# A change to a kernel

A Trainium2 kernel in Tile. Each change is traced through the code before it is run; then its result is given, and at the end why.

## The inputs

From the reference program:

~~~python
D_MODEL = 1024
BATCH = 1
SEQ = 512
DEPTH = 2
HEAD_DIM = 64
ATTN_Q_HEADS = D_MODEL // (2 * HEAD_DIM)
ATTN_KV_HEADS = max(1, ATTN_Q_HEADS // 4)
RET_HEADS = D_MODEL // (2 * HEAD_DIM)
ATTN_WIDTH = ATTN_Q_HEADS * HEAD_DIM
KV_WIDTH = ATTN_KV_HEADS * HEAD_DIM
RET_WIDTH = RET_HEADS * HEAD_DIM
MIX_WIDTH = ATTN_WIDTH + RET_WIDTH
IN_SPLITS = (ATTN_WIDTH,
             ATTN_WIDTH + KV_WIDTH,
             ATTN_WIDTH + 2 * KV_WIDTH,
             ATTN_WIDTH + 2 * KV_WIDTH + RET_WIDTH,
             ATTN_WIDTH + 2 * KV_WIDTH + 2 * RET_WIDTH,
             ATTN_WIDTH + 2 * KV_WIDTH + 3 * RET_WIDTH)
IN_WIDTH = ATTN_WIDTH + 2 * KV_WIDTH + 4 * RET_WIDTH
WINDOW = 128
ATTN_BLOCK = 128
RET_CHUNK = 128
ROPE_THETA = 10000.0
RET_THETA = 10000.0
D_FF = ((8 * D_MODEL // 3 + 127) // 128) * 128
LN_EPS = 1e-5
GN_EPS = 1e-6
DEEPNORM_ALPHA = (2 * DEPTH) ** 0.25
DEEPNORM_BETA = (8 * DEPTH) ** -0.25
DEPTH_2 = 1
N_META = 16
A_HEADS = 4
A_DK = 64
def setup_inputs(seed=0):
    out = dict(first_inputs(seed))
    for name, value in second_inputs(seed + 1).items():
        if name != "x":
            out[name + "_2"] = value
    return out
def setup_inputs(seed=0):
    import zlib
    import numpy as np
    out = dict(_drawn_inputs(seed))
    spreads = {}
    factors = {'attn_sinks': 8.0,
     'ffn1_norm_2': 4.47,
     'a_q_norm_2': 5.986,
     'a_k_norm_2': 6.563,
     'a_subln_2': 7.926,
     'b_kv_norm_2': 8.0,
     'b_q_norm_2': 8.0,
     'ffn2_norm_2': 8.0}
    for name, (base, spread) in spreads.items():
        noise = np.random.default_rng([zlib.crc32(name.encode()), seed]).standard_normal(out[name].shape)
        drawn = base * np.exp(spread * noise) if base else spread * noise
        out[name] = __import__('jax').numpy.asarray(drawn.astype(out[name].dtype))
    for name, factor in factors.items():
        out[name] = (out[name] * factor).astype(out[name].dtype)
    return out
~~~

## The kernel

This version passes the check below. Parts that the changes do not touch are left out, as marked.

~~~python
import math
from collections import deque
from contextlib import ExitStack
import numpy as np
import concourse.bass as bass
import concourse.tile as tile
from concourse import mybir
from concourse._compat import with_exitstack
F32 = mybir.dt.float32
F32R = mybir.dt.float32r
I32 = mybir.dt.int32
AF = mybir.ActivationFunctionType
OP = mybir.AluOpType
PSUM = bass.MemoryType.PSUM
ALPHA = 4.0 ** 0.25
NPT = 6
SIDE = 2
SP = 2
# ... lines 19 to 24 stand in the diff
def beside(c):
    if c == 1:
        return [[], [0, 1, 2, 3], [4, 5, 6, 7], []], 4
    if c == len(CHUNKS) - 1:
        return [[], [], [], [0, 1]], 2
    return [[2 * j, 2 * j + 1] for j in range(4)], 2
def stepped(c, j):
    return c > 1 or j > 0
NEG = -1.0e30
GROUPS = ("T", "V", "more", "K1", "ya", "ic")
TAKEN = -3.0e38
class Step:
    def __init__(self, part, heavy, run, after, ready, frees):
        self.part, self.heavy, self.run, self.after, self.ready, self.frees = part, heavy, run, after, ready, frees
        self.issued, self.end = False, 0.0
class Weights:
    RAW = 4
    def __init__(self, nc, pool, kinds, src, plan, scalar, lo_engines):
        self.nc, self.pool, self.src = nc, pool, src
        self.plan, self.scalar, self.lo_engines = plan, scalar, lo_engines
        self.parts, r = [], 0
        for k in kinds:
            if k == "S0":
                pair, r = (r, r + 1), r + 2
            if k == "W":
                self.parts.append((k, (r,)))
                r += 1
            else:
                self.parts.append((k, pair))
        self.n_raw = r
        self.raw, self.arrives, self.spent, self.user = {}, {}, set(), {}
        for i, (k, rs) in enumerate(self.parts):
            for x in rs:
                self.user[x] = i
        self.ready, self.pending, self.chain = {}, [], {}
        self.n_dma = self.n_prep = self.n_get = 0
        self.free = deque(("own", f"w{i}") for i in range(4))
        self.lent, self.used = set(), {}
        self.fence = self.scr = None
        self.scr_last = []
    def lend(self, group, *tiles):
        self.lent.add(group)
        for t in tiles:
            if isinstance(t, tuple):
                self.free.append((group, t))
# ... lines 70 to 86 left out
        w = self.pool.tile([128, 1024], F32, name="wraw", tag="wraw", bufs=self.RAW)
# ... lines 88 to 100 left out
    def _add(self, part, heavy, run, after=(), ready=0.0, frees=()):
# ... lines 102 to 104 left out
    def pump(self, n=1, force=False):
        for _ in range(n):
# ... lines 107 to 115 left out
            soon = self.plan.t["P"] + SB
# ... lines 117 to 128 left out
    def _begin(self, i, kind, rs, slot):
# ... lines 130 to 140 left out
        at = max(self.arrives[r] for r in rs)
        raw = [self.raw.get(r) for r in rs]
        ch = self.chain
        def split(src, n, after=(), frees=(), ready=0.0):
            h = self._add(i, False, lambda: self.scalar.activation(hi[:, :n], src, AF.Copy), after, ready)
            return self._add(i, True, lambda e: e.tensor_sub(lo[:, :n], src, hi[:, :n]), [h], 0.0, frees)
        if kind == "W":
            split(raw[0], 1024, (), rs, at)
        elif kind == "S0":
            ch["lo"] = split(raw[0], 1024, (), (), at)
        elif kind == "SA":
            a, b = raw
            scr = self.scr
            one = self._add(i, True, lambda e: e.tensor_sub(scr[:, 512:], a[:, :512], b[:, :512]), self.scr_last, at)
            two = self._add(i, True, lambda e: e.tensor_add(b[:, :512], b[:, :512], b[:, 512:]), [one], at)
# ... lines 156 to 166 left out
    def advance(self, upto=-1):
        t = self.plan.t
        more = True
        while more:
            more = False
            for s in self.pending:
# ... lines 173 to 176 left out
                if not must and ready > t["P"]:
# ... lines 178 to 180 left out
                if s.heavy:
                    on_v = max(t["V"], t["L"]) + 1.1 < max(t["G"], t["L"]) + 2.3
                    if not must and far and t["V" if on_v else "G"] > t["P"] + LB:
                        continue
                elif not must and far and t["S"] > t["P"] + SB:
# ... lines 186 to 215 left out
        slot, hi, lo = self.ready.pop(i)
# ... lines 217 to 226 left out
class Job:
    def __init__(self, steps=None, kind="light", ready=0.0, rank=1):
        self.steps, self.kind, self.ready, self.rank, self.cond = steps, kind, ready, rank, None
        self.end = {}
class Plan:
# ... lines 232 to 236 left out
        self.used, self.before, self.slots, self.psum = {}, {}, {}, set()
# ... lines 238 to 273 left out
    def op(self, e, us, writes, reads, shared=False):
        start = max(self.t[e], self.t["L"]) if shared else self.t[e]
        spans = []
        for ap, w in [(a, True) for a in writes] + [(a, False) for a in reads]:
# ... lines 278 to 284 left out
            for q0, q1, d0, d1, end, ew, ee in self.used.get(name, ()):
                if (w or ew) and q0 < p0 + pn and p0 < q1 and d0 < c1 and c0 < d1:
                    if ee != e:
                        start = max(start, end + self.LAG)
                    elif e != "P" and ew and not w:
# ... lines 290 to 300 left out
class Room:
    owner = {}
    def __init__(self, plan, pool, words, name, n):
        self.plan, self.pool, self.words, self.name = plan, pool, words, name
# ... lines 305 to 315 left out
    def take(self, shape, dtype):
        now = self.plan.t["P"]
# ... lines 318 to 335 left out
    def __init__(self, plan, pool, psum=False):
        self.plan, self.pool, self.psum = plan, pool, psum
# ... lines 338 to 343 left out
class Engine:
    def __init__(self, plan, key, engine):
        self.plan, self.key, self.engine = plan, key, engine
    def __getattr__(self, name):
        f = getattr(self.engine, name)
        def call(*args, **kw):
# ... lines 350 to 360 left out
            for a in writes[-1:] if self.key == "P" else writes + reads:
# ... lines 362 to 365 left out
            if self.key == "P":
# ... lines 367 to 375 left out
def build(ctx, tc, t, out, stop=None, dbg=None):
    nc = tc.nc
    ctx.enter_context(tc.manual_schedule())
    plan = Plan()
    V, S, G, PE = (Engine(plan, k, e) for k, e in zip("VSGP", (nc.vector, nc.scalar, nc.gpsimd, nc.tensor)))
    const = Pool(plan, ctx.enter_context(tc.tile_pool(name="const", bufs=1)))
    main = Pool(plan, ctx.enter_context(tc.tile_pool(name="main", bufs=1)))
    wpool = Pool(plan, ctx.enter_context(tc.tile_pool(name="weights", bufs=1)))
    ps = Pool(plan, ctx.enter_context(tc.tile_pool(name="ps", bufs=1, space=PSUM)), True)
    accs, ss, ms = Room(plan, ps, 512, "acc", 4), Room(plan, ps, 512, "s", 2), Room(plan, ps, 512, "m", 2)
    tmps, smalls = Room(plan, main, 528, "tmp", 7), Room(plan, main, 16, "small", 9)
    def want(room, *shapes, spare=0):
        n = len(shapes)
        while True:
            if room.count() < n + spare:
                yield lambda: room.count() >= n + spare
                continue
            at = room.when(n)
            if at <= plan.t["P"] + 0.2:
                break
            yield at
        r = [room.take(u, F32) for u in shapes]
        return r[0] if n == 1 else r
    def have(room, shape=(128, 512), dtype=F32):
        while True:
            until(lambda: room.count() > 0)
            at, now = room.when(1), plan.t["P"]
            if at <= now + 0.2:
                break
            if not run_due():
                idle(min([at] + [due(j) for j in eligible() if due(j) > now]))
        return room.take(shape, dtype)
# ... lines 408 to 415 left out
    B, C = Ctx(), Ctx()
    B.x, B.h = ("xh", "xl"), ("Qa", "Qb")
    C.zo = 16
    def newx(tags):
        return [main.tile([128, 8, 528], F32R, name="x", tag=g) for g in tags]
    X = newx(B.x)
# ... lines 422 to 445 left out
    def split_x(k, half):
        yield there[k, half]
        c = slice(256 * half, 256 * half + 256)
        z = Z[:, k, 16 + c.start:16 + c.stop]
        S.activation(X[0][:, k, c], z, AF.Copy)
        yield
        either(256).tensor_sub(X[1][:, k, c], z, X[0][:, k, c])
    def load_rest():
# ... lines 454 to 457 left out
        nc.gpsimd.dma_start(Z[:, :, 0:16], t["meta"])
# ... lines 459 to 464 left out
    B.jobs, B.lanes, B.side, B.norm = [], 2, 1, {}
    def spawn(steps, kind="light", rank=1):
        job = Job(steps, kind, max(plan.cur.end.values(), default=0.0) + plan.LAG, rank)
        B.jobs.append(job)
        return job
    def eligible():
        pick = []
        for kind, lanes in (("light", 99), ("heavy", B.lanes), ("side", B.side), ("slow", 1)):
            pick += sorted((j for j in B.jobs if j.kind == kind), key=lambda j: j.rank)[:lanes]
        return [j for j in pick if j.cond is None or j.cond()]
    def step(job):
        job.cond, job.end = None, {}
        last, plan.cur = plan.cur, job
        k = next(job.steps, False)
        plan.cur = last
        if k is False:
            B.jobs.remove(job)
# ... lines 482 to 489 left out
    def due(j):
        at = j.ready
        if j.kind == "slow":
            at = max(at, plan.t["V"] - SLOW)
        if j.rank > 1:
            at = max(at, plan.t["V"] - BACK, plan.t["S"] - BACK)
        return at
    def run_due():
        ran = False
        while True:
            for j in eligible():
                if due(j) <= plan.t["P"]:
# ... lines 502 to 510 left out
    def idle(upto):
        n = int((upto - plan.t["P"]) * WARM / 0.118)
        rooms = [r for r in (ms, ss, accs) if r.open and r._at(r.open[0]) <= plan.t["P"]]
# ... lines 514 to 519 left out
        plan.t["P"] = max(plan.t["P"], upto)
    def until(done):
        while not done():
            W.advance()
            W.pump()
            if not run_due() and not done():
                idle(min(due(j) for j in eligible()))
    def drain():
        until(lambda: not B.jobs)
# ... lines 529 to 542 left out
    class Norm:
        def __init__(self, kind, halves, g=None, b=None, rms=None, xo=0):
            self.kind, self.halves, self.g, self.b, self.rms, self.xo = kind, halves, g, b, rms, xo
            self.zo = C.zo
# ... lines 547 to 552 left out
        def less(self, m):
            if self.kind == "rms" or self.c is None:
                return False
            self.full.add(m)
            until(lambda: self.shift not in B.jobs)
            return True
        def _acc(self, m, h):
# ... lines 560 to 562 left out
            if self.kind != "rms" and m not in self.full:
                yield lambda: self.shift not in B.jobs
                either(n).tensor_sub(z, z, self.c[:, c0:c1])
                yield
            if self.kind == "both":
                q = yield from want(tmps, (128, n))
# ... lines 569 to 585 left out
            q = self.s2[:, c0:c1] if first else (yield from want(tmps, (128, n)))
            S.activation(q, z, AF.Square)
            if self.kind != "rms":
# ... lines 589 to 605 left out
        def z(self, m, *halves):
            if self.s2 is None:
                if self.kind == "both":
                    self.s2 = have(ss, (128, 4, 8))
                elif self.kind == "ln":
                    lt = main.tile([128, 2, 528], F32, name="lt", tag="V")
                    self.s1, self.s2 = lt[:, 0], lt[:, 1]
                else:
                    self.s2 = have(tmps, (128, 528))
            if self.kind != "rms" and m == 0 and self.c is None:
                self.wait = list(halves)
                return
            if self.kind != "rms" and self.c is None:
                self.c = have(tmps, (128, 512), F32R)
                self.shift = spawn(self.first_mean(), rank=0)
                for h in self.wait:
                    spawn(self._acc(0, h), rank=1 + h)
            for h in halves:
                spawn(self._acc(m, h), rank=1 + h)
        def toks(self, half):
            c0, c1 = self.halves[half]
            return [(c, min(128, c1 - c)) for c in range(c0, c1, 128)]
        def stats(self, half):
            tk = self.toks(half)
# ... lines 630 to 634 left out
            if self.kind == "both":
                S1, S1g, S1b, S2, S2g = (self.s2[:, 2 * half:2 * half + 2, j] for j in (0, 1, 2, 4, 5))
# ... lines 637 to 639 left out
                for i, (c, w) in enumerate(tk):
                    for j, u in sums:
                        PE.matmul(p[:w, j, i, 0:2], u[:, c:c + w], ones, start=True, stop=True)
                S1, S2 = (p[:, j, 0:nt, 0] for j in range(2))
            if self.kind == "rms":
                if short < 128:
                    V.memset(v, 1.0)
                V.tensor_scalar(v[:, :full], S2[:, :full], 1.0 / 1024, 1e-6, op0=OP.mult, op1=OP.add)
                if full < nt:
                    V.tensor_scalar(v[:short, full:], S2[:short, full:], 1.0 / 1024, 1e-6, op0=OP.mult, op1=OP.add)
            else:
                mu = st[:, 5]
                V.tensor_scalar(mu, S1, 1.0 / 1024, None, op0=OP.mult)
                V.tensor_mul(a, mu, mu)
                V.scalar_tensor_tensor(v, S2, 1.0 / 1024, a, op0=OP.mult, op1=OP.subtract)
                V.tensor_scalar(v, v, 1e-5, None, op0=OP.add)
            rsqrt(v, nt, out=r)
            if self.kind != "rms":
                yield
                V.tensor_mul(mr, r, mu)
            if self.kind == "both":
                q, b, u = st[:, 6], st[:, 7], st[:, 8]
                V.tensor_mul(q, mu, S1g)
                V.scalar_tensor_tensor(q, q, -2.0, S2g, op0=OP.mult, op1=OP.add)
                V.scalar_tensor_tensor(q, a, tot[:, 0:1], q, op0=OP.mult, op1=OP.add)
                V.scalar_tensor_tensor(b, mu, tot[:, 1:2], S1b, op0=OP.mult, op1=OP.add)
                V.tensor_mul(u, r, q)
                V.scalar_tensor_tensor(u, b, 2.0, u, op0=OP.mult, op1=OP.add)
                V.tensor_mul(u, u, r)
                V.tensor_scalar(u, u, 1.0 / 1024, tot[:, 2:3], op0=OP.mult, op1=OP.add)
                rsqrt(u, nt, out=R)
            if self.kind != "both":
                drop(p)
            self.st = r, mr, R
        def bcast(self, half):
            c0, c1 = self.halves[half]
            n = c1 - c0
            rows = self.st[:{"rms": 1, "ln": 2, "both": 3}[self.kind]]
            ps_ = yield from want(ms, *[(128, 512)] * ((len(rows) + 1) // 2))
            if len(rows) < 3:
                ps_ = [ps_]
            for k, r in enumerate(rows):
                for i, (c, w) in enumerate(self.toks(half)):
                    o = (k % 2) * n + c - c0
                    PE.matmul(ps_[k // 2][:, o:o + w], r[:w, i:i + 1].to_broadcast([w, 128]), identf[:w, :w],
# ... lines 685 to 691 stand in the diff
            z = self.zs(k, half)
            y = z
            if self.kind != "rms":
                V.tensor_mul(z, z, p[0])
                V.tensor_sub(z, z, p[1])
                yield
                S.activation(z, z, AF.Identity, scale=self.g[:, k:k + 1], bias=self.b[:, k:k + 1])
            if self.kind != "ln":
                yield
                y = yield from want(tmps, (128, n))
                V.scalar_tensor_tensor(y, z, self.rms[:, k:k + 1], p[-1], op0=OP.mult, op1=OP.mult)
                yield
            d = slice(c0 + self.xo, c1 + self.xo)
            S.activation(x[0][:, k, d], y, AF.Copy)
            yield
            either(n).tensor_sub(x[1][:, k, d], y, x[0][:, k, d])
            if self.kind != "ln":
                drop(y)
            self.done[half].add(k)
            if len(self.done[half]) == 8:
                drop(*self.banks[half])
        def run(self, half, x):
            yield lambda: self.taken[half] == 8
            if self.taken == [8, 8] and self.c is not None:
                drop(self.c)
                self.c = None
            yield from self.stats(half)
            if half == 1 and self.kind != "ln":
                drop(self.s2)
# ... lines 721 to 728 stand in the diff
        z = Z[:, m, C.zo + c0:C.zo + c1]
        if first and C.alpha is not None:
            V.scalar_tensor_tensor(z, z, C.alpha, p[:, :c1 - c0], op0=OP.mult, op1=OP.add)
        else:
            V.tensor_add(z, z, p[:, :c1 - c0])
        drop(p)
    def project(kind, kts, act, whole, first, norm=None, x=None, early=(), more=0, tail=3, hold=None, sink=None):
        n = len(kts)
        def mult(p, w, i, c0, c1, stop):
            mm3(p[:, :c1 - c0], (w[0][:, i], w[1][:, i]), act(kts[i], c0, c1), i == 0, stop)
        def run(m, w, c0, c1):
            p = have(accs)
            less = norm is not None and norm.less(m)
            for i in range(n):
                mult(p, w, i, c0, c1, i == n - 1 and not less)
                tick()
            if less:
                PE.matmul(p[:, :c1 - c0], minus[:, 0:1].to_broadcast([128, 128]), norm.c[:, c0:c1], start=False, stop=True)
            into_z(m, c0, c1, p, first)
            if sink is not None:
                sink(m, c0, c1)
        split = 8 - tail if norm is not None else 8
        m0 = 0
        later = []
        if early:
            m0 = 4 + more
            c0, c1 = whole[0]
            ws = [W.get(kind, (n, 128)) for _ in range(4)]
            hold(0)
            pp = [have(accs) for _ in range(4)]
            for ei, es in enumerate(early):
                if ei == len(early) - 1:
                    for _ in range(more):
                        hold(-1)
                        ws.append(W.get(kind, (n, 128)))
                        pp.append(have(ss))
                        for e in early[:-1]:
                            for i in e:
                                mult(pp[-1], ws[-1], i, c0, c1, False)
                                tick()
                    drain()
                elif ei:
                    hold(ei)
                for m in range(len(ws)):
                    for i in es:
# ... lines 774 to 797 left out
        spawn(norm.run(0, x), rank=0)
        B.norm = {h: (lambda k, h=h: k in norm.done[h]) for h in range(2)}
        def rest():
            yield lambda: 0 in norm.pr
            for m in later:
                norm.z(m, 1)
                yield plan.t["P"] + 0.7
# ... lines 805 to 809 left out
        spawn(norm.run(1, x), rank=0)
    class Turned:
# ... lines 812 to 814 left out
        def work(self, k, x, source, halves):
# ... lines 816 to 818 left out
            if source == "Z":
                y = [Z[:, i, C.zo + c0:C.zo + c2] for i in (k, k + 4)]
            else:
                y = yield from want(tmps, (128, c2 - c0), (128, c2 - c0))
                for i in range(2):
                    either(2 * n).tensor_add(y[i], x[0][:, k + 4 * i, c0:c2], x[1][:, k + 4 * i, c0:c2])
                yield
            t = yield from want(tmps, (128, 2, n))
            (b11, b12), (b21, b22) = ((u[:, :n], u[:, n:]) for u in y)
            for i in range(2):
                if i == 0:
                    either(n).tensor_sub(t[:, 0], b12, b11)
                    yield
                    either(n).tensor_sub(t[:, 1], b22, t[:, 0])
                else:
                    either(n).tensor_sub(t[:, 0], b22, b12)
                    either(n).tensor_sub(t[:, 1], t[:, 1], b21)
                yield
                for u in range(2):
                    S.activation(self.t[1 + 2 * i + u][0][:, k], t[:, u], AF.Copy)
                yield
                for u in range(2):
                    either(n).tensor_sub(self.t[1 + 2 * i + u][1][:, k], t[:, u], self.t[1 + 2 * i + u][0][:, k])
            drop(t)
            if source != "Z":
                drop(*y)
    def parts_of(a, n):
        f = a.shape[1]
        return ([a[:, i:i + 4 * n].rearrange("p (a b) -> p a b", a=4) for i in range(0, f - 4 * n + 1, 4 * n)],
                [a[:, i:i + 1024] for i in range(0, f - 1023, 1024)])
    def turned1(n):
        k1, ya = (blk.tile([128, 2048], F32R, name="turned", tag=g) for g in ("K1", "ya"))
        s0, s1, y0 = (blk.tile([128, 1024], F32R, name="turned", tag=g) for g in ("sg0", "sg1", "yr0"))
        pt = main.tile([128, 3072], F32R, name="turned", tag="pt")
        (a, p), (b, q), (c, r) = (parts_of(u, n) for u in (k1, ya, pt))
        return Turned([(a[0], a[1]), (b[0], b[1])], [(c[0], c[1]), tuple(parts_of(u, n)[0][0] for u in (s0, s1))],
                      [tuple(p), tuple(q), tuple(r[:2]), (s0, s1)], [(r[2], y0)],
                      blk.tile([128, 1024], F32, name="sums", tag="decay"))
    def turned2(n):
        va = blk.tile([128, 16 * n], F32R, name="turned", tag="va")
        ic = blk.tile([128, 8 * n], F32R, name="turned", tag="ic")
        pt = main.tile([128, 8 * n], F32R, name="turned", tag="pt")
        (a, p), (b, q), (c, r) = (parts_of(u, n) for u in (va, ic, pt))
        return Turned([(a[0], a[1]), (a[2], a[3])], [(b[0], b[1]), (c[0], c[1])],
                      [tuple(p[:2]), tuple(p[2:4]), tuple(q[:2]), tuple(r[:2])], [],
                      blk.tile([128, 1024], F32, name="sums", tag="tb"))
    def ffn(halves, x, norm, newx, turned, source, sink=None, first=((0, 1, 2, 3),)):
        whole = [(halves[0][0], halves[-1][1])]
        if whole[0][1] > 512:
            whole = halves
        n = halves[0][1] - halves[0][0]
        T = turned(n)
        W.take_back(*GROUPS)
        assert W.idle(*GROUPS)
        W.scr = T.scr
        W.lend("more", *T.more)
        gates, H = {}, {}
        def finish(m, dst, s, h, c0, c1):
            S.activation(dst[:, 0, m, c0:c1], h, AF.Copy)
            yield
            either(c1 - c0).tensor_sub(dst[:, 1, m, c0:c1], h, dst[:, 0, m, c0:c1])
            drop(h)
        def gate(i, dst, pa, pu, c0, c1):
            n = c1 - c0
            s, h = yield from want(tmps, (128, n), (128, n))
            S.activation(s, pa[:, :n], AF.Silu)
            drop(pa)
            yield
            V.scalar_tensor_tensor(h, s, 0.5, pu[:, :n], op0=OP.mult, op1=OP.mult)
            drop(pu, s)
            yield
            yield from finish(i, dst, s, h, c0, c1)
        def mult_x(p, w, k, c0, c1):
            mm3(p[:, :c1 - c0], (w[0][:, k], w[1][:, k]), (x[0][:, k, c0:c1], x[1][:, k, c0:c1]), k == 0, k == 7)
            tick()
        def up(m, i, dst, ws, c0, c1):
            pp = []
            for j in range(2):
                if j == len(ws):
                    ws.append(W.get("W", (8, 128)))
                p = have(accs)
                for k in range(8):
                    mult_x(p, ws[j], k, c0, c1)
                pp.append(p)
            gates.setdefault(m, []).append(spawn(gate(i, dst, *pp, c0, c1)))
        def first_ups(features, dst):
            ws, pp = [], {}
            accs.also = [ss]
            for half, groups in ((0, first), (1, [[0, 1], [2, 3]])):
                c0, c1 = halves[half]
                for group in groups:
                    for j in group:
                        if j == len(ws):
                            ws.append(W.get("W", (8, 128)))
                        pp[j] = have(accs)
                    for k in range(8):
                        normed(half, k)
                        for j in group:
                            mult_x(pp[j], ws[j], k, c0, c1)
                    for j in group:
                        if j % 2:
# ... lines 920 to 922 left out
                            if half:
# ... lines 924 to 926 left out
        def block(k0, half):
            c0, c1 = halves[half]
            return [u[:, k0:k0 + 4, c0:c1] for u in x]
        def seven(m, i, dst, beside):
            b11, b12, b21, b22 = block(0, 0), block(0, 1), block(4, 0), block(4, 1)
            (c0, _), (_, c2) = halves
            s, u, q = (have(tmps, (128, 2, n)) for _ in range(3))
# ... lines 934 to 938 left out
            def then(f, *after):
                def steps():
                    yield lambda: not any(j in B.jobs for j in after)
                    f()
                return spawn(steps(), rank=0)
# ... lines 944 to 950 left out
            pa = have(accs)
# ... lines 952 to 954 left out
            pb = have(accs)
            mult(pb, w1, 0, T.t[2], True)
            j2 = then(over(q[:, 0], s[:, 0], pb, OP.add), j1)
            until(lambda: j1 not in B.jobs)
# ... lines 959 to 964 left out
            pc = have(accs)
# ... lines 966 to 969 left out
            pd = have(accs)
# ... lines 971 to 973 left out
            pe = have(accs)
# ... lines 975 to 977 left out
            until(lambda: j5 not in B.jobs)
# ... lines 979 to 981 left out
            def rest():
# ... lines 983 to 987 left out
                yield lambda: j3 not in B.jobs and j6 not in B.jobs
# ... lines 989 to 993 left out
            gates[m] = [spawn(rest(), rank=0)]
            next(beside)
            W.pump(4)
        def ready(c):
            until(lambda: not any(j in B.jobs for m in CHUNKS[c] for j in gates.get(m, ())))
        def down(p, w, w0, c, c0, c1, start, stop):
            for i in range(len(CHUNKS[c])):
                mm3(p[:, :c1 - c0], (w[0][:, w0 + i], w[1][:, w0 + i]),
                    (H[c][:, 0, i, c0:c1], H[c][:, 1, i, c0:c1]), start and i == 0, stop and i == len(CHUNKS[c]) - 1)
                tick()
        def downs(c, ms, per):
            w = None
            for i, m in enumerate(ms):
                if i == 0:
                    ready(c)
                    w = W.get("W", (8, 128))
                if i == (len(ms) + 1) // 2:
                    yield
                for c0, c1 in whole:
                    p = have(accs)
                    down(p, w, i * len(CHUNKS[c]), c, c0, c1, True, True)
                    into_z(m, c0, c1, p, c == 0)
            if w is not None:
                W.done(w)
            while True:
                yield
        jobs = [spawn(T.work(k, x, source, halves), rank=2) for k in range(4)]
        last = len(CHUNKS) - 1
        for c, features in enumerate(CHUNKS):
            if c == last:
                W.take_back("V")
            H[c] = dst = main.tile([128, 2, 4, 528], F32R, name="H", tag=B.h[c % 2])
            if c == 0:
                first_ups(features, dst)
                continue
            runs, per = beside(c)
            for j, m in enumerate(features):
                run = downs(c - 1, runs[j], per)
                if stepped(c, j):
                    if jobs:
                        until(lambda: not any(u in B.jobs for u in jobs))
                        jobs = []
                        accs.also = [ss, ms]
                        W.lend("V", main.tile([128, 1, 2, 1024], F32R, name="lent", tag="V"))
                    seven(m, j, dst, run)
                else:
                    ws = []
                    for c0, c1 in whole:
                        up(m, j, dst, ws, c0, c1)
                    W.done(*ws)
                    W.pump(4)
        accs.also = []
        W.fence = W.after(7) if norm is not None else None
        W.lend("T", *T.spare)
        ready(last)
        ws = {}
        def final(m, c0, c1):
            if m < 2:
                if 0 not in ws:
                    ws[0] = W.get("W", (8, 128))
            elif m not in ws:
                ws[m] = W.get("W", (8, 128))
            p = have(accs)
            less = norm is not None and norm.less(m)
            if m < 2:
                down(p, ws[0], 4 * m, last, c0, c1, True, not less)
            else:
                down(p, ws[m], 0, last - 1, c0, c1, True, False)
                down(p, ws[m], 4, last, c0, c1, False, not less)
            if less:
                PE.matmul(p[:, :c1 - c0], minus[:, 0:1].to_broadcast([128, 128]), norm.c[:, c0:c1], start=False, stop=True)
            into_z(m, c0, c1, p, False)
            if sink is not None:
                sink(m, c0, c1)
        for m in range(2):
            for c0, c1 in whole:
                final(m, c0, c1)
            if norm is not None:
                norm.z(m, 0, 1)
        W.done(ws[0])
        if norm is None:
            for m in range(2, 8):
                final(m, *whole[0])
                W.done(ws[m])
            return
        for m in range(2, 8):
            final(m, *norm.halves[0])
            norm.z(m, 0)
        spawn(norm.run(0, newx), rank=0)
        B.norm = {h: (lambda k, h=h: k in norm.done[h]) for h in range(2)}
        for m in range(2, 8):
            final(m, *norm.halves[1])
            norm.z(m, 1)
            W.done(ws[m])
        spawn(norm.run(1, newx), rank=0)
    h1 = [(0, 256), (256, 512)]
    def cut(a):
        return lambda k, c0, c1: (a[0][:, k, c0:c1], a[1][:, k, c0:c1])
    def lnparams(l, i):
        o = (l * 3 + i) * 16
        return lnp[:, o:o + 8], lnp[:, o + 8:o + 16]
    def dump():
        drain()
        nc.sync.dma_start(dbg, Z)
    def tok_group(kpu, ncols, nu, x, toks, passes, evac, before=None, halves=False):
        ws = [None] * nu
        for pi, ts in enumerate(passes):
            pp = {i: have(accs) for i in ts}
# ... lines 1102 to 1143 left out
        B.pt = main.tile([128, NPT // 2, 2, 512], F32R, name="pt", tag="pt")
        B.pts = list(range(NPT // 2))
        B.pz = [0, 1]
# ... lines 1147 to 1154 left out
    def rotated(p, kind, i, nh, dst, scale, flag, key, v=None):
        a, b = yield from want(tmps, (128, nh, 64), (128, nh, 64))
# ... lines 1157 to 1178 left out
    def mixer1(l, x, norm):
# ... lines 1180 to 1195 left out
        B.attn, B.lanes = 0, 3
        def attn(n, g):
# ... lines 1198 to 1205 left out
            es = yield from want(tmps, (128, 2, 256), (128, 2, 256), spare=SP)
            sk = sink[:, l, 4 * g:4 * g + 4]
            for hp in range(2):
# ... lines 1209 to 1219 left out
                if hp == 0:
                    yield "P"
# ... lines 1222 to 1272 left out
        def retention(hf, RT, vv, sg):
# ... lines 1274 to 1279 left out
            def part(h, pi, order):
# ... lines 1281 to 1287 left out
                u = yield from want(tmps, (128, 512), spare=SP)
# ... lines 1289 to 1324 left out
                if h % 2 == 0:
                    st["ot"] = yield from want(tmps, (128, 512))
# ... lines 1327 to 1333 left out
        def group_norm(hf, pr, ot, sg):
            sm = yield from want(smalls, (128, 16))
            mu, v = sm[:, 0:8], sm[:, 8:16]
            d, q = yield from want(tmps, (128, 8, 64), (128, 8, 64))
# ... lines 1338 to 1343 left out
            V.tensor_reduce(mu, pv, axis=mybir.AxisListType.X, op=OP.add)
# ... lines 1345 to 1350 left out
            V.tensor_reduce(v, q, axis=mybir.AxisListType.X, op=OP.add)
# ... lines 1352 to 1387 left out
        tok_group(2, 512, 4, x, tok1, all4, R1[1], before=lambda: until(lambda: "attn" in ready))
        tok_group(2, 512, 4, x, tok1, all4, R1[2], before=lambda: until(lambda: ("pv", 0) in ready))
# ... lines 1390 to 1397 left out
        B.x, B.h = B.h, B.x
        X = newx(B.x)
        def hold(i):
            if i:
                until(lambda: (("y", 3 + i) if i > 0 else ("pv", 1)) in ready)
                return
            until(lambda: all(("y", f) in ready for f in range(4)))
            W.lend("ya", blk.tile([128, 1, 2, 1024], F32R, name="lent", tag="ya"))
        W.fence = W.after(8)
        project("W", list(range(8)), cut(Y), [(0, 512)], True, norm, X, early=[[0, 1, 2, 3], [4], [5], [6], [7]],
                more=MORE, tail=TAIL, hold=hold)
        return X
# ... lines 1410 to 1413 left out
    def bias_prep():
        yield plan.t["P"] + 60.0
        rb, oneh, vrs = yield from want(tmps, (33, 8), (33, 384), (8, 384))
        V.memset(rb, 1.0)
        nc.gpsimd.dma_start(rb[:32], t["relb"])
        nc.gpsimd.dma_start(oneh, t["onehot"])
        yield plan.t["P"] + 10.0
        p = yield from want(ms, (128, 512))
        PE.matmul(p[:8, :384], rb, oneh, start=True, stop=True)
        V.tensor_copy(vrs, p[:8, :384])
        drop(p, rb, oneh)
        yield
        nc.gpsimd.dma_start(vr1, vrs)
        drop(vrs)
        nc.gpsimd.dma_start(vr.rearrange("p h x -> p (h x)"),
                            bass.AP(tensor=vr1.tensor, offset=vr1.offset, ap=[[0, 128], [1, 3072]]))
    vr1 = dram.tile([8, 384], F32, name="vr1")
    vr = dram.tile([128, 8, 384], F32, name="vr")
    def both_prep():
        g, b = lnparams(1, 2)
        u = yield from want(tmps, (128, 8, 4))
        V.memset(u, 0.0)
        V.memset(wts[:, :, 0:4:3], 1.0)
        V.tensor_mul(wts[:, :, 1], g, g)
        V.tensor_mul(wts[:, :, 2], g, b)
        V.tensor_copy(u[:, :, 0:2], wts[:, :, 1:3])
        V.tensor_mul(u[:, :, 2], b, b)
        yield
        p = yield from want(ss, (128, 512))
        for m in range(8):
            PE.matmul(p[:, 0:4], ones[:, 0:1].to_broadcast([128, 128]), u[:, m], start=m == 0, stop=m == 7)
        V.tensor_scalar(tot[:, 0:1], p[:, 0:1], 1.0, None, op0=OP.mult)
        V.tensor_scalar(tot[:, 1:2], p[:, 1:2], -1.0, None, op0=OP.mult)
        V.tensor_scalar(tot[:, 2:3], p[:, 2:3], 1.0 / 1024, 1e-6, op0=OP.mult, op1=OP.add)
        drop(p, u)
    def meta_stats():
        q, v = yield from want(tmps, (128, 8, 16), (128, 16))
        S.activation(q, Z[:, :, 0:16], AF.Square)
        yield
        V.tensor_reduce(v, q.rearrange("p k t -> p t k"), axis=mybir.AxisListType.X, op=OP.add)
        yield
        p = yield from want(ss, (128, 512))
        PE.matmul(p[:16, 0:2], v, ones, start=True, stop=True)
        w = q[:16, 0, 0:1]
        V.tensor_scalar(w, p[:16, 0:1], 1.0 / 1024, 1e-6, op0=OP.mult, op1=OP.add)
        r = rsqrt(w, 1, 16, q[:16, 0, 1:2])
        yield
        PE.matmul(p[:, 16:32], r.to_broadcast([16, 128]), identf[:16, :16], start=True, stop=True)
# ... lines 1462 to 1471 stand in the diff
    tot = main.tile([128, 3], F32, name="tot")
    C.alpha = ALPHA
    h2 = [(0, 264), (264, 528)]
    splits = {(k, h): spawn(split_x(k, h), rank=h) for h in range(2) for k in range(8)}
    B.norm = {h: (lambda k, h=h: splits[k, h] not in B.jobs) for h in range(2)}
    spawn(load_rest())
    for l in range(2):
        ffn(h1, X, Norm("ln", h1, *lnparams(l, 0)), X0 := newx(B.x), turned1, "Z",
            first=((0, 1, 2, 3),) if l else ((0,), (1,), (2,), (3,)))
        X = X0
        if l == 0:
            spawn(bias_prep())
        if stop == f"ffn{l}":
            return show(Z)
        X = mixer1(l, X, Norm("ln", h1, *lnparams(l, 1)))
        if stop == f"mix{l}":
            return show(Z)
        X0 = newx(B.x)
        if l == 0:
            ffn(h1, X, Norm("ln", h1, *lnparams(l, 2)), X0, turned1, "Z")
            X = X0
            if stop == f"two{l}":
# ... lines 1494 to 1507 stand in the diff
    blk = Pool(plan, ctx.enter_context(tc.tile_pool(name="block2", bufs=1)))
    gains = blk.tile([128, 7], F32, name="gains")
    gq = blk.tile([128, 4], F32, name="gq")
    ga_q, ga_k, g_sub, g_kv, g_lat = gq[:, 0:1], gains[:, 1:2], gq[:, 1:2], gains[:, 3:5], gq[:, 2:4]
    far = blk.tile([128, 8], F32, name="far")
    lam = blk.tile([128, 4], F32, name="lam")
    neg_lam = lam[:, 3:4]
    tri = blk.tile([128, 128], F32, name="tri")
    def prep2():
        yield plan.t["P"] + 30.0
        nc.gpsimd.dma_start(gains, t["gains"])
        nc.gpsimd.dma_start(tri, t["tri"])
        nc.gpsimd.dma_start(far, bass.AP(tensor=t["relb"].tensor, offset=t["relb"].offset + 31 * 8,
                                         ap=[[0, 128], [1, 8]]))
        lv = yield from want(tmps, (128, 4, 64))
        nc.gpsimd.dma_start(lv, bass.AP(tensor=t["lamv"].tensor, offset=t["lamv"].offset,
                                        ap=[[0, 128], [64, 4], [1, 64]]))
        yield plan.t["P"] + 10.0
        V.tensor_scalar(gq[:, 0:1], gains[:, 0:1], 0.125, None, op0=OP.mult)
        V.tensor_scalar(gq[:, 1:2], gains[:, 2:3], 0.8, None, op0=OP.mult)
        V.tensor_scalar(gq[:, 2:4], gains[:, 5:7], 1.0 / 16, None, op0=OP.mult)
        V.tensor_mul(lv[:, 0], lv[:, 0], lv[:, 1])
        V.tensor_mul(lv[:, 2], lv[:, 2], lv[:, 3])
        V.tensor_reduce(lam[:, 0:2], lv[:, 0:4:2], axis=mybir.AxisListType.X, op=OP.add)
        drop(lv)
        yield
        S.activation(lam[:, 0:2], lam[:, 0:2], AF.Exp)
        yield
        V.tensor_sub(lam[:, 2:3], lam[:, 1:2], lam[:, 0:1])
        V.tensor_scalar(lam[:, 3:4], lam[:, 2:3], -0.2, None, op0=OP.add)
    def bias_table(h0):
        tb = blk.tile([128, 4, 256], F32, name="tb", tag="tb")
        nc.gpsimd.dma_start(tb, bass.AP(tensor=vr.tensor, offset=vr.offset + h0 * 384 + 127,
                                        ap=[[8 * 384 - 1, 128], [384, 4], [1, 256]]))
        return tb
    def width(n):
        return 144 + 128 * n
    def pieces(n):
        return [(0, width(n))] if n < 3 else [(0, 272), (272, 528)]
    def regions(n):
        w = width(n)
        return ([(0, w - 256, None)] if w > 256 else []) + [(max(0, w - 256), w, max(0, 256 - w))]
    tokp = [(128 * i, 128) for i in range(4)] + [(512, 16)]
    tokq = [(16 + 128 * i, 128) for i in range(4)]
    def mixer2(x, norm):
# ... lines 1553 to 1556 left out
        B.lanes, B.side = 3, SIDE
# ... lines 1558 to 1578 left out
        iwT = have(tmps, (8, 512))
# ... lines 1580 to 1593 left out
        pp = [have(accs) for _ in range(4)]
# ... lines 1595 to 1603 left out
        for j in range(5):
# ... lines 1605 to 1607 left out
            p = have(accs)
# ... lines 1609 to 1616 left out
        def index_weights():
            yield lambda: not any(j in B.jobs for j in evs)
# ... lines 1619 to 1626 left out
        def index(n):
# ... lines 1628 to 1642 left out
            for h in range(8):
                e = yield from want(tmps, (128, w), spare=SP)
# ... lines 1645 to 1654 left out
                yield "P"
# ... lines 1656 to 1673 left out
        def indexed():
            until(lambda: all(("idx", n) in ready for n in range(4)))
        def ev_norm(dst, g, key, rows):
            def steps(i, p, d):
# ... lines 1678 to 1680 left out
                a = (yield from want(tmps, (128, 8, 64)))[:n]
# ... lines 1682 to 1684 left out
                V.tensor_reduce(v, a, axis=mybir.AxisListType.X, op=OP.add)
# ... lines 1686 to 1705 left out
        B.scored = B.valued = 0
        left = [4] * 4
        def attn_a(n, h):
# ... lines 1709 to 1713 left out
            if n:
                es = yield from want(tmps, (128, w), (128, w), spare=SP)
            else:
                es = yield from want(tmps, (128, 2, w), spare=SP)
                es = [es[:, 0], es[:, 1]]
            for m in range(2):
                r = slice(64 * m, 64 * m + 64)
                last = -NEG
                cuts = sum(len([1 for r0, r1, _ in regions(n) if max(r0, a) < min(r1, b)]) for a, b in pieces(n))
                j = 0
                for a, b in pieces(n):
# ... lines 1725 to 1727 left out
                    for ra, rb_, c in regions(n):
# ... lines 1729 to 1734 left out
                        V.tensor_tensor_reduce(es[m][:, lo:hi], s[:, lo - a:hi - a], b_in, -1.0, last,
                                               OP.add, OP.min, o)
                        last = o
# ... lines 1738 to 1782 left out
        def sub_norm(n):
            o = oa[:, n]
            sm = yield from want(smalls, (128, 16))
            q = yield from want(tmps, (128, 4, 128))
# ... lines 1787 to 1789 left out
            V.tensor_reduce(v, q, axis=mybir.AxisListType.X, op=OP.add)
# ... lines 1791 to 1819 left out
        def latent_key(i, p):
# ... lines 1821 to 1823 left out
            a = (yield from want(tmps, (128, 256)))[:n]
# ... lines 1825 to 1848 left out
        for h in range(4):
            w = W.get("W", (8, 128))
            p = have(accs)
# ... lines 1852 to 1864 left out
        B.latents = 0
        def latent(n, hp):
# ... lines 1867 to 1873 left out
            a = yield from want(tmps, (128, 2, 256))
# ... lines 1875 to 1907 left out
        def attn_b(np_, h):
# ... lines 1909 to 1914 left out
                Y["B"] = main.tile([128, 2, 4, 512], F32R, name="yB", tag=B.h[1])
# ... lines 1916 to 1918 left out
            if np_:
                *es, bm = yield from want(tmps, *[(128, 528)] * 3, spare=SP)
                es_ = es + [bm]
            else:
                e, bm = yield from want(tmps, (128, 528), (128, 528), spare=SP)
# ... lines 1924 to 1931 left out
            for m, n in enumerate(ns):
# ... lines 1933 to 1936 left out
                last = -NEG
# ... lines 1938 to 1940 left out
                for a, b in pieces(n):
# ... lines 1942 to 1945 left out
                    for ra, rb_, c in regions(n):
# ... lines 1947 to 1951 left out
                        V.tensor_tensor_reduce(e[:, lo:hi], s[:, lo - a:hi - a], b_in, -1.0, last,
                                               OP.add, OP.min, o)
                        last = o
# ... lines 1955 to 2016 left out
        B.lanes = LANES
        ss.also, ms.also = [accs], [accs]
        until(lambda: B.valued == 16)
        cv = blk.tile([128, 2, 5, 512], F32R, name="cv", tag="va")
        for i, (c, n) in enumerate(tokp):
            p = have(accs)
# ... lines 2023 to 2028 left out
        until(lambda: all(("ya", n) in ready for n in range(4)) and B.latents == 8)
        ss.also, ms.also = [], []
        def hold(i):
            if i:
                until(lambda: all(("y", p, max(i - 1, 0)) in ready for p in range(2)))
        X = newx((B.x[1], B.h[0]))
        B.x, B.h = (B.x[1], B.h[0]), (B.x[0], B.h[1])
        W.fence = W.after(8)
        project("W", list(range(8)), lambda k, c0, c1: [Y["AB"[k // 4]][:, u, k % 4, c0:c1] for u in range(2)],
                [(0, 512)], True, norm, X, early=[[0, 1, 2, 3], [4], [5], [6], [7]], more=MORE, tail=TAIL, hold=hold)
        return X
    spawn(prep2())
    X0 = newx(B.x)
    ffn(h2, X, Norm("rms", h2, rms=rmp[:, 8:16]), X0, turned2, "X")
    X = X0
    if stop == "bffn":
        return show(Z)
    C.zo = 16
    X = mixer2(X, Norm("rms", h1, rms=rmp[:, 16:24]))
# ... lines 2048 to 2051 left out
    ffn(h1, X, None, None, turned2, "X", sink=store)
# ... lines 2053 to 2055 left out
def lay_out(inputs):
# ... lines 2057 to 2061 left out
    def put(w, kind="W"):
# ... lines 2063 to 2067 left out
    def ffn(wa, wu, wd):
# ... lines 2069 to 2089 left out
        last = len(CHUNKS) - 1
        down(last, [0, 1])
        both = np.r_[rows(last - 1), rows(last)]
        for m in range(2, 8):
            put(wd[both, m * 128:m * 128 + 128])
    half = np.r_[0:64:2, 1:64:2]
    slots = [p + 4 * g for p in range(4) for g in range(2)]
# ... lines 2097 to 2099 left out
    def mix(l):
# ... lines 2101 to 2105 left out
        for hf in range(2):
            hs = range(4 * hf, 4 * hf + 4)
            group(w[:, np.concatenate([o + h * 64 + half for o in (768, 1280) for h in hs])], 2)
# ... lines 2109 to 2145 left out
    lnp = np.stack([np.stack([f[f"ln{i}_{q}"] for q in "gb"], 1) for i in (1, 2, 3)], 1)
# ... lines 2147 to 2150 left out
    d["meta"] = ft(f["meta_tokens_2"])
# ... lines 2152 to 2203 left out
~~~

## The check

Each version is built for the chip and then run in the instruction-level simulator with its race detector on. The run must end, and the outputs must be finite and agree with the reference within bounds. A version can fail by a data race, a semaphore race, a deadlock, NaN or inf, wrong values, a read of memory that it has not written, or a refusal by the build. The simulator fills memory that was never written with NaN and refuses most reads of bytes that still belong to an earlier tile. Tile gives a tile its slot at its first write; tiles of one tag take their slots in the order in which the code first writes them, while other ready work may be reordered; a deadlock over slots is found when the kernel is built. The race detector takes semaphore waits and drains, with what follows from them, as order. Queue order serves between TensorE's matmuls and transposes, except in the row-tile case below; on another engine it does not order a compute instruction's write after an earlier compute instruction's read, whatever the distance. It also counts as data races, when nothing orders them, two engines on one PSUM bank and 32-partition quadrant, reads included; two matmuls from different row tiles of one tiling mode into one bank and quadrant; and two Pool instructions in which different Q7 cores both read or both write the same 16 partitions, the cores being counted from each operand's start partition. A wait on an engine's compute instruction covers its earlier compute instructions. Most reads of SBUF or PSUM bytes last written under another tensor's name are refused, padding included.

## Change 1, to the kernel above

~~~diff
--- before.py
+++ after.py
@@ -19,6 +19,7 @@
 SLOW, BACK, RA, AHEAD, SB, LB = 2, 1.6, 0, 2, 0, 0
 LANES = 4
 MORE, TAIL, WARM = 1, 3, 0.8
+PACE = {"ln": 1.1, "rms": 0.7, "both": 1.5}
 GAMMA = [1.0 - 2.0 ** (-5.0 - h) for h in range(8)]
 EARLY = 2
 CHUNKS = [[0, 1]] + [list(range(2 + 4 * c, 6 + 4 * c)) for c in range(5)]
@@ -685,7 +686,8 @@
                               start=True, stop=True)
             self.banks[half] = ps_
             self.pr[half] = [ps_[k // 2][:, (k % 2) * n:(k % 2) * n + n] for k in range(len(rows))]
-        def apply(self, half, x, k):
+        def apply(self, half, x, k, at):
+            yield at
             c0, c1 = self.halves[half]
             n = c1 - c0
             p = self.pr[half]
@@ -721,8 +723,9 @@
             yield
             yield from self.bcast(half)
             yield
+            at = max(plan.t["P"], plan.t["V"]) - 0.8
             for k in range(8):
-                spawn(self.apply(half, x, k), rank=RA)
+                spawn(self.apply(half, x, k, at + PACE[self.kind] * k), rank=RA)
     def normed(half, k):
         until(lambda: half not in B.norm or B.norm[half](k))
     def into_z(m, c0, c1, p, first):
@@ -1462,10 +1465,13 @@
         S.activation(mb, p[:, 16:32], AF.Copy)
         drop(p, q, v)
     def meta_apply(x):
-        y = have(tmps, (128, 8, 16))
+        yield lambda: meta not in B.jobs
+        y = yield from want(tmps, (128, 8, 16))
         V.tensor_mul(y, Z[:, :, 0:16], mb[:, None, :].to_broadcast([128, 8, 16]))
         V.tensor_mul(y, y, rmp[:, 0:8, None].to_broadcast([128, 8, 16]))
+        yield
         S.activation(x[0][:, :, 0:16], y, AF.Copy)
+        yield
         V.tensor_sub(x[1][:, :, 0:16], y, x[0][:, :, 0:16])
         drop(y)
     wts = main.tile([128, 8, 4], F32, name="wts")
@@ -1494,14 +1500,15 @@
                 return show(Z)
     spawn(both_prep())
     mb = main.tile([128, 16], F32, name="mb")
-    spawn(meta_stats())
+    meta = spawn(meta_stats())
+    of_meta = spawn(meta_apply(X0))
     n3 = Norm("both", h1, *lnparams(1, 2), rms=rmp[:, 0:8], xo=16)
     ffn(h1, X, n3, X0, turned1, "Z")
     X = X0
     C.alpha, C.zo = None, 0
     W.take_back(*GROUPS)
     assert W.idle(*GROUPS)
-    meta_apply(X)
+    until(lambda: of_meta not in B.jobs)
     st1.close()
     if stop == "one":
         return show(Z)
~~~

### Trace

1. The hunks in order.
 - `PACE` is a new table of host-side numbers, with no memory behind it.
 - `apply` gains a parameter `at` and begins with `yield at`. It touches Z, the broadcast banks in `self.banks[half]`, the tmps and `x[0]`/`x[1]`.
 - `run` computes `at` and spawns eight `apply` jobs at `at + PACE[kind] * k`.
 - `meta_apply` becomes a generator: it waits for `meta`, takes one tmp through `want`, and yields between its instructions. It touches Z[:, :, 0:16], `mb`, `rmp` and columns 0:16 of X0.
 - The main sequence spawns `meta_apply(X0)` before `ffn(h1, X, n3, X0, ...)`. The call that stood after the ffn becomes `until(lambda: of_meta not in B.jobs)`.

2. Does a numeric yield work as a job condition? `both_prep`'s neighbours `bias_prep` and `prep2` use `yield plan.t["P"] + 60.0` and `+ 30.0`, and `due` compares `j.ready` with `plan.t["P"]`. For "ln", k = 0 is due at `at`, k = 3 at `at` + 3.3, and k = 7 at `at` + 7.7. When nothing is due, `until` calls `idle(min(due(j) ...))`, which ends with `plan.t["P"] = max(plan.t["P"], upto)`. The clock therefore reaches each time, and the host loop cannot stall on these numbers.

3. Can the delay let a reader of `x` come before its writer is emitted? Readers in `first_ups` call `normed(half, k)`, which waits on `B.norm[half](k)`, that is `k in norm.done[h]`. `self.done[half].add(k)` still follows both writes, the S copy and the subtract. The banks are dropped only when `len(self.done[half]) == 8`, so they stay held for longer and are never released early. This closes. The keys "ln", "rms" and "both" cover every kind that is constructed.

4. The changed operands in `meta_apply` are the same SBUF fp32 and float32r tiles as before, on V and S. The shape [128, 8, 16] is 128 words per partition and fits the 528-word tmp. The condition `meta not in B.jobs` puts the `S.activation(mb, ...)` write before the multiply that reads `mb`. Z columns 0:16 come from the `t["meta"]` load. `n3` is built while `C.zo = 16`, so the ffn writes Z from column 16 on, and the earlier read of Z[:, :, 0:16] meets the same values.

5. Which slots does X0 occupy? At the end of `mixer1` stand `B.x, B.h = B.h, B.x` and `X = newx(B.x)`, and this X is returned. The loop then runs `X0 = newx(B.x)` with no swap between. `newx` makes `main.tile([128, 8, 528], F32R, name="x", tag=g)` for each tag, and `main` has `bufs=1`. With l = 0, mixer1 swaps ("xh","xl") to ("Qa","Qb"), and with l = 1 it swaps back. Before the third ffn of l = 1, X therefore sits in xh and xl, and X0 names xh and xl as well. One slot exists per tag, so X0[0] can be written only after X[0] is released. The ffn's H tiles take the other pair, `tag=B.h[c % 2]`, so neither X nor X0 lies there.

6. Until when is X read? In `ffn(h1, X, n3, X0, ...)`, `x` is X. `first_ups` calls `mult_x`, whose matmul reads `x[0][:, k, c0:c1]` and `x[1]`. Chunk 1 with j = 0 uses `up`, which reads x for k = 0 to 7. Every later feature uses `seven`, which takes `block(0, 0)` to `block(4, 1)` of `x`. CHUNKS holds [0, 1] and five groups of four, so the last `seven` is for feature 21 in chunk 5. X is live through all 22 features. In the passing code the first write to X0 came from `norm.run(0, newx)`, spawned after the last chunk, so the reuse of the slot was safe.

7. When does the new `meta_apply` write X0? It is a "light" job of rank 1, and `eligible` admits 99 of those. `meta_stats` needs two tmps and one ss bank, then runs through a handful of steps. `ffn` calls `normed` in `first_ups` for every k, each through `until`, and `mult_x` calls `tick()`. Could some condition hold `meta_apply` until the sevens are over? Its only ones are `meta not in B.jobs` and one free tmp. Nothing names the ffn's reads of X. `meta_stats` is held only by its own rooms, and `first_ups` alone passes through 16 `normed` calls. Chunks 1 to 5 follow with 20 features, during which ready jobs run. The body of `tick` is left out, but `until` is printed and calls `run_due`.

8. What does that order mean for the machine? `S.activation(x[0][:, :, 0:16], y, AF.Copy)` is the first write of X0[0], hence its request for slot xh. The release of X[0] depends on all of its accessors, among them the PE matmuls of the later features. The schedule is manual, so the S queue keeps this copy where the code emits it. Behind it on ScalarE stand the Silu activations of `gate`, the H copies in `finish`, and the `AF.Copy` weight splits in `_begin`. The matmuls of later features need those split weights and the psum tiles which the gates free. The cycle is: the copy into X0 waits for the release of X; the release waits for later PE reads of X; those reads wait for ScalarE work behind the copy. The manual schedule keeps ScalarE's instructions in the order in which the code emits them, so the later activations cannot overtake it.

9. Does touching only columns 0:16 avoid it? X under h1 uses columns 0 to 511 with xo = 0, and X0's columns 0:16 overlap those in bytes. The slot is granted for the whole tile in any case. The V subtract into `x[1][:, :, 0:16]` has the same conflict with xl. If the X0 write were admitted early instead, later reads of X would meet another tile's bytes; slot acquisition comes first and blocks.

10. Remaining place: `until(lambda: of_meta not in B.jobs)` before `st1.close()` finishes the host generator, but only after the order above has been recorded. Which tiles `st1` holds is left out, and this does not bear on the cycle.

11. Weighing: pacing the applies closes on `done` and `normed`. The early first write of X0 into the single xh/xl slots, while X is still read by up to 22 features, has no closing line and does not depend on fine timing. The forecast is a slot deadlock, found when the kernel is built.

Verdict before the run: it deadlocks (chance of passing: 6 in 100).

### Result

The version deadlocked.

~~~text
DeadlockException: Deadlock detected!
Tile wraw_16690 (needed by I-16691, InstDMACopy from kernel.py::89) is waiting for a slot of tag 'wraw' (without tag= or offset=, a tile's tag is its name) of pool 'weights' (bufs=4); all of that tag's slots are held by wraw_16144, wraw_16281, wraw_16322, wraw_16353.
Tile x_16305 (needed by I-16511, InstActivation from kernel.py::351) is waiting for a slot of tag 'xh' of pool 'main' (bufs=1); all of that tag's slots are held by x_15626.
If the tiles on a line above must be live at the same time, raise bufs= for their tag or give some of them another tag.
  line 2206, in kernel: with tile.TileContext(nc) as tc:
~~~

## Trying a fix

Step 8 found this fault: x_16305 is X0's half on xh, I-16511 the copy in meta_apply, x_15626 the X still read; wraw_16690 stalls behind that. The repair must hold the copy until every feature's read of X is emitted; `0 in n3.pr` says so, while keeping the job.

~~~diff
--- before.py
+++ after.py
@@ -1466,5 +1466,5 @@
         drop(p, q, v)
     def meta_apply(x):
-        yield lambda: meta not in B.jobs
+        yield lambda: meta not in B.jobs and 0 in n3.pr
         y = yield from want(tmps, (128, 8, 16))
         V.tensor_mul(y, Z[:, :, 0:16], mb[:, None, :].to_broadcast([128, 8, 16]))
~~~

`n3.pr[0]` is filled in `bcast`, reached only by the `norm.run(0, newx)` that ffn spawns after all features, so no read of X follows the copy. `n3` is bound before ffn runs any job. The remaining risks are a left-out initialisation of `pr`, which `project` already queries early, one tmp taken during the norm, and the paced applies holding broadcast banks longer. Those look bounded, because the clock always reaches their times. Chance of passing: 85 in 100.

The patched version passed the check.

The run confirms that holding the copy for `0 in n3.pr` removes the slot deadlock and that no further fault stopped the check; the patched version was not run on a chip. The patch cures the fault. It waits somewhat longer than needed, through half 0's statistics and broadcast, and gives up the overlap of `meta_apply` with the feature loop; half 1's finals can still overlap it.

## Why change 1 failed

That a tile gets its slot at its first write comes from the check's description; that `xh` has one slot comes from `bufs=1`, and the message shows x_15626 still holding it. Before the change, `meta_apply(X)` stood after the whole ffn call, so each matmul reading the old X had been emitted before the copy. That the held weight tiles follow from splits queued behind the copy is likely; the message prints only the two waits.

On a chip. The build stops while the instructions are being ordered, so no program exists and nothing reaches a chip.

The trace in hindsight. The forecast was right. Steps 5 to 8 decided it: shared tags, reads through the last feature, an unguarded early write, and ScalarE order. The patched version, which changes only the condition of `meta_apply`, bears them out by passing.

Step 7 is false in "`first_ups` alone passes through 16 `normed` calls". With the default `first=((0, 1, 2, 3),)` half 0 has one group and half 1 has two, each with 8 calls, so the count is 24. The argument stands.

Step 5 is false in "the third ffn of l = 1": the loop calls `ffn` once before `mixer1`, and the call with `n3` is the second of that layer. The tags it names are right.

Step 2 is false in "`due` compares `j.ready` with `plan.t["P"]`": `due` only returns a time, and `run_due` makes the comparison.

Step 7 also leaned on `tick`, which is left out, but named the printed `until` as support.

To carry over. When the first write of a tile is moved earlier, check whether all slots of its tag are still held by tiles that later instructions use, and whether work those instructions need is queued behind the write.
